# A change to a kernel

A Trainium2 kernel in raw Bass. Each change is traced through the code before it is run; then its result is given, and at the end why.

## The inputs

From the reference program:

~~~python
D_MODEL = 1024
BATCH = 1
SEQ = 256
DEPTH = 1
EPS = 1e-6
CONV_WIDTH = D_MODEL
CONV_K = 3
GDN_HEADS = 8
GDN_DK = 128
GDN_DV = 128
GDN_CONV_K = 4
GDN_CHUNK = 64
GDN_QK = GDN_HEADS * GDN_DK
GDN_VW = GDN_HEADS * GDN_DV
D_FF = 256 * ((8 * D_MODEL // 3 + 255) // 256)
FFN_CONV_K = 3
IN_SPLITS = (CONV_WIDTH, CONV_WIDTH, CONV_WIDTH, GDN_QK, GDN_QK, GDN_VW, GDN_VW, GDN_HEADS, GDN_HEADS, D_MODEL, D_MODEL)
IN_WIDTH = sum(IN_SPLITS)
N_HEADS_A = 8
HEAD_DIM_A = 64
ROPE_DIM_A = HEAD_DIM_A // 4
NOPE_DIM_A = HEAD_DIM_A - ROPE_DIM_A
KV_RANK = 128
IDX_HEADS = 8
IDX_DIM = 32
IDX_ROPE_DIM = IDX_DIM // 4
TOPK_MAX = 256
N_HEADS_B = 8
HEAD_DIM_B = 64
WIDTH_A = N_HEADS_A * HEAD_DIM_A
WIDTH_B = N_HEADS_B * HEAD_DIM_B
MIX_WIDTH = WIDTH_A + WIDTH_B
Q_BLOCK = 128
ROPE_THETA = 500000.0
PEER_HEADS = 8
N_KEYS = 128
N_EXPERTS = N_KEYS * N_KEYS
PEER_KEY_DIM = 128
PEER_TOPK = 16
PEER_CHUNK = 128
IN_COLS = sum(IN_SIZES)
_drawn_inputs = setup_inputs
def setup_inputs(seed=0):
    out = dict(first_inputs(seed))
    for name, value in second_inputs(seed + 1).items():
        if name != "x":
            out[name + "_2"] = value
    return out
def setup_inputs(seed=0):
    import zlib
    import numpy as np
    out = dict(_drawn_inputs(seed))
    spreads = {}
    factors = {'gdn_norm_g': 5.913,
     'norm_ffn_g': 3.335,
     'g_mix_2': 2.732,
     'g_kv_2': 7.882,
     'g_out_a_2': 8.0,
     'g_out_b_2': 8.0,
     'g_ffn_2': 5.813}
    for name, (base, spread) in spreads.items():
        noise = np.random.default_rng([zlib.crc32(name.encode()), seed]).standard_normal(out[name].shape)
        drawn = base * np.exp(spread * noise) if base else spread * noise
        out[name] = jnp.asarray(drawn.astype(out[name].dtype))
    for name, factor in factors.items():
        out[name] = (out[name] * factor).astype(out[name].dtype)
    return out
~~~

## The kernel

This version passes the check below. Parts that the changes do not touch are left out, as marked.

~~~python
from contextlib import ExitStack
import numpy as np
import concourse.bass as bass
from concourse import mybir
F32 = mybir.dt.float32
U32 = mybir.dt.uint32
I32 = mybir.dt.int32
ALU = mybir.AluOpType
ACT = mybir.ActivationFunctionType
AX = mybir.AxisListType
P = 128
S = 256
NT = S // P
D = 1024
KT = D // P
H = 8
EPS = 1e-6
FAR = -3e38
NOPE, ROPE, IDX, IROPE = 48, 16, 32, 8
TAKE, PK = 64, 16
THETA = 500000.0
TWO_PI = (6.28125, 0.0019350051879882812, 3.019915981956753e-07)
SLOTS, DIAGS = 12, 8
FF = 2816
FT = FF // P
BANK = 512
LEVELS = 7
BIG = 1e30
C_ID, C_ONE = 0, P
# ... lines 30 to 34 left out
C_SEL = C_NEG + NT * S
C_IOTA = C_SEL + H * P
C_END = C_IOTA + 16
# ... lines 38 to 66 left out
for _name, (_row, _n) in VEC.items():
    _done = 0
    while _done < _n:
        _m = min(_n - _done, P - (_row + _done) % P)
        VEC_PIECES.append((_name, _row + _done, _m, _done))
# ... lines 72 to 79 stand in the diff
w_up ffn_conv_w w_down norm_final_g c_2 positions_2 w_ada_2 b_ada_2 g_mix_2 w_in_2 g_kv_2 w_uk_2 w_uv_2 b_forget_2
g_out_a_2 g_out_b_2 w_out_2 g_ffn_2 w_peer_q_2 peer_keys1_2 peer_keys2_2 peer_u_2 peer_v_2 g_final_2""".split()
SEMAPHORES = """const_in vec_in x_in row_in eps_done vt_ready vt_done rt_done xn_done tr_done hTa hTd pair_ready silu_done
ab_ready ab_dve ab_act gates_done gt_ready gt_done sq_done sum_ready sqrt_done qk_done row_ready row_done qd_done
# ... lines 84 to 88 left out
wout_ready x3_done best_done soft_done eid_done gelu_done weight_done dot_done vsum_done
wuk_zero diag_done pe_used x_final final_done h2_done""".split()
class Chain:
    def __init__(self, eng, sem):
        self.eng, self.sem, self.n = eng, sem, 0
    def __call__(self, ins):
        ins.then_inc(self.sem, 1)
        self.n += 1
    def wait(self):
        self.eng.wait_ge(self.sem, self.n)
# ... lines 99 to 105 left out
def pair_table():
    names = ("h0a h0b tok0 fb0 key qb0a idx0 qb0b sc0a sc0b sc0c sc0d kb0a kb0b lg00 lg01 qa0 lg02 pT00 kn0 va0 lg03 pT01 pT02 qr0 pT03 vb0 "
# ... lines 108 to 110 left out
             "pq10 ks10a ks10b pq11 ks11a ks11b pq12 ks12a ks12b pq13 ks13a ks13b").split()
    turns = [len(range(b, PAIR0, 4)) for b in range(4)]
    table, wide, at = {}, 4, PAIR0
    for name in names:
        if name == "|":
            wide = 2
            continue
        b = at % 4 if wide == 4 else len(table) % 2
        table[name] = (at, b, turns[b])
        turns[b] += 1
# ... lines 121 to 156 stand in the diff
    return table
GATHER = slot_table()
def weight_blocks(A):
    w_in = A["w_in"][0].rearrange("(k p) n -> p k n", p=P)
    at = {"bg": 0, "cg": 1024, "xv": 2048, "q": 3072, "k": 4096, "v": 5120, "z": 6144, "ga": 7184, "gb": 8208}
    out = []
    count = {}
    def add(name, src, k, n, signal, by):
        count[signal] = count.get(signal, 0) + by
        out.append((name, src, k, n, signal, count[signal]))
    def inp(name, half):
        c = at[name] + half * BANK
        add(name, w_in[:, :, c:c + BANK], KT, BANK, "pair_ready", 2)
# ... lines 170 to 173 left out
    for half in range(2):
# ... lines 175 to 179 left out
        for half in range(2):
# ... lines 181 to 192 left out
    def until(name, src, n, signal, count):
        out.append((name, src, KT, n, signal, count))
# ... lines 195 to 200 left out
        for half in range(2):
# ... lines 202 to 219 left out
def program(nc, A, out):
    ctx = ExitStack()
    with ctx:
        def sb(name, shape, dt=F32):
            return ctx.enter_context(nc.sbuf_tensor(name, shape, dt))
        def sem(name):
            return ctx.enter_context(nc.semaphore(name))
        cst = sb("cst", [P, C_END])
        vec = sb("vec", [P, VT * P])
        x = sb("x", [P, NT, D])
        xn = sb("xn", [P, NT, D])
        hT = sb("hT", [P, KT, S])
        wr = [sb(f"wr{i}", [P, KT * BANK]) for i in range(NS)]
        small = sb("small", [H, 8, S])
        gate_par = sb("gate_par", [H, 4])
        stat = sb("stat", [P, 48])
# ... lines 236 to 244 left out
        ident = cst[:, C_ID:C_ID + P]
        ones = cst[:, C_ONE:C_ONE + P]
        def region(kb, n):
            return arena[:, kb * 256:kb * 256 + n]
# ... lines 249 to 259 left out
        DT, LT, X, XT, Vb = (heads16(62 + 8 * i) for i in range(5))
# ... lines 261 to 304 left out
        scr = [region(82, 2 * H * P).rearrange("p (f h c) -> p f h c", f=2, h=H),
               region(0, 2 * H * P).rearrange("p (f h c) -> p f h c", f=2, h=H)]
        gffn, gfin, keys = region(82, D), region(82, D), region(86, P)
        keysT = sb("keysT", [P, P])
        diag = region(90, DIAGS * P).rearrange("p (r c) -> p r c", r=DIAGS)
        cand = region(94, 2 * S).rearrange("p (h c) -> p h c", h=2)
        hot = region(96, 4 * S)
        top = region(100, 64).rearrange("p (g c) -> p g c", g=4)
        topf = region(100, 128)[:, 64:128].rearrange("p (g c) -> p g c", g=4)
        topi = arena[:, 100 * 256 + 128:100 * 256 + 192].bitcast(U32).rearrange("p (g c) -> p g c", g=4)
        best = region(100, 224)[:, 192:224]
        bpos = arena[:, 100 * 256 + 224:101 * 256].bitcast(U32)
        babu = arena[:, 101 * 256:101 * 256 + 64].bitcast(U32).rearrange("p (m c) -> p m c", m=2)
        babf = region(101, 128)[:, 64:128].rearrange("p (m c) -> p m c", m=2)
        pick = region(101, 192)[:, 128:192].rearrange("p (m c) -> p m c", m=2)
        eid = arena[:, 102 * 256:103 * 256].bitcast(U32).rearrange("p (t c) -> p t c", t=NT)
        gsoft = region(103, NT * P).rearrange("p (t c) -> p t c", t=NT)
# ... lines 322 to 332 stand in the diff
        landed = [16 * sum(2 if b[0] == "up" else 1 for b in blocks[i % NS:i + 1:NS]) for i in range(len(blocks))]
        def slot(i):
            k, n = blocks[i][2:4]
# ... lines 336 to 342 stand in the diff
        def filled(name):
            return PAIR[name][0] + 1
        def bank_of(name):
            return bank[PAIR[name][1]]
        def emptied(eng, name):
            _, b, turn = PAIR[name]
            eng.wait_ge(bank_free[b], turn + 1)
# ... lines 350 to 356 left out
        def _(sp):
            sp.dma_start(x[:, :, :], A["x"][0].rearrange("(t p) d -> p t d", p=P)).then_inc(s["x_in"], 16)
            sp.dma_start(cst[:, :], A["consts"][:, :]).then_inc(s["const_in"], 16)
            for name, row, m, r0 in VEC_PIECES:
                flat = A[name]
                while len(flat.shape) > 2:
                    flat = flat.rearrange("a b c -> (a b) c")
                if len(flat.shape) == 1:
                    flat = flat.unsqueeze(0)
                src = flat.rearrange("a (r c) -> (a r) c", c=P)
                t, r = divmod(row, P)
                sp.dma_start(vrow[r:r + m, t, :], src[r0:r0 + m, :]).then_inc(s["vec_in"], 16)
            for i, name in enumerate(("gdn_A_log", "gdn_dt_bias")):
                sp.dma_start(gate_par[:, i:i + 1], A[name].rearrange("a h -> h a")).then_inc(s["vec_in"], 16)
            sp.dma_start(gate_par[:, 3:4], A["b_forget_2"].rearrange("a h -> h a")).then_inc(s["vec_in"], 16)
# ... lines 372 to 375 left out
            for i, (name, src, k, cols, _, _) in enumerate(blocks):
                if i >= NS:
                    sp.wait_ge(s[blocks[i - NS][4]], blocks[i - NS][5])
                if name == "up":
                    for g in range(2):
                        half = slot(i)[:, :, g * 2 * P:(g + 1) * 2 * P]
                        sp.dma_start(half, src[:, :, g, :]).then_inc(w_in[i % NS], 16)
                else:
                    sp.dma_start(slot(i), src).then_inc(w_in[i % NS], 16)
                if name == "up":
                    ups += 1
                    for j in ADA_AT.get(ups - 2, ()):
                        if j >= 2:
                            sp.wait_ge(s["ada_used"], j - 1)
                        sp.dma_start(ada[j % 2], w_ada[:, :, j * BANK:(j + 1) * BANK]).then_inc(ada_in[j % 2], 16)
                if name == "tok":
                    sp.wait_ge(s["wuk_zero"], 1)
                    sp.dma_start(wuk[:, :, ROPE:], A["w_uk_2"][0]).then_inc(s["small_in"], 16)
                    sp.dma_start(wuv, A["w_uv_2"][0].rearrange("r h n -> r (h n)")).then_inc(s["small_in"], 16)
                    sp.dma_start(fbw[:, :, :], A["w_in_2"][0].rearrange("(k p) n -> p k n", p=P)[:, :, 2488:2496]).then_inc(s["small_in"], 16)
                    sp.wait_ge(s["pair_ready"], MOD0 + 9)
                    sp.dma_start(gffn, A["g_ffn_2"][0].partition_broadcast(P)).then_inc(s["ffg_in"], 16)
                    for n, key in enumerate(("peer_keys1_2", "peer_keys2_2")):
                        sp.dma_start(keys[:, n * 64:(n + 1) * 64], A[key][0]).then_inc(s["ffg_in"], 16)
                    sp.wait_ge(s["ada_used"], 12)
                    for j in range(2):
                        sp.dma_start(piece_at(j), pieces[j]).then_inc(p_in[j % 2], 16)
                if name == "wo" and blocks[i - 1][0] == "wo":
                    sp.wait_ge(s["mix_done"], 4)
                    sp.dma_start(nfg, A["norm_final_g"].partition_broadcast(P)).then_inc(s["row_in"], 16)
            for j in range(2, len(pieces)):
# ... lines 407 to 413 stand in the diff
                sp.dma_start(out[0, t * P:(t + 1) * P, :], x[:, t, :]).then_inc(s["out_done"], 16)
            sp.wait_ge(s["out_done"], 16 * NT)
        @block.tensor
        def _(pe):
            pairs = [0]
            def weights(i):
                pe.wait_ge(w_in[i % NS], landed[i])
# ... lines 421 to 510 left out
            for n in range(8):
                src, g = (vT, n) if n < 4 else (kT, n - 4)
                t, h0 = g // 2, 4 * (g % 2)
# ... lines 514 to 518 left out
            for n in range(8):
                g = n % 4
                t, h0 = g // 2, 4 * (g % 2)
# ... lines 522 to 644 left out
            at = {"tok": i, "qb": i + 1, "kb": i + 2, "qa": i + 3, "vb": i + 4, "wout": i + 5, "wpq": i + 7}
# ... lines 646 to 726 left out
                nc.tensor.matmul(o[:, :], latT, wuv, start=True, stop=True).then_inc(s["pair_ready"], 1)
# ... lines 728 to 756 left out
            def mixed(t, unit):
                br, pr = unit < 4, unit % 4
                if unit == 0:
# ... lines 760 to 762 left out
                    else:
                        for b in (2, 3):
                            pe.wait_ge(bank_free[b], max(v[2] for v in PAIR.values() if v[1] == b) + 1)
# ... lines 766 to 787 left out
            def key_scores(t, j):
                emptied(pe, f"pq{t}{j}")
                for half in range(2):
                    o = claim_bank(f"ks{t}{j}{'ab'[half]}")
                    r = slice(64 * half, 64 * half + 64)
                    for f in range(2):
                        mm = nc.tensor.matmul(o[:, f * P:(f + 1) * P], qpT[r, 2 * j + f, :], keysT[r, :], start=True, stop=True)
# ... lines 795 to 807 stand in the diff
                    pe.wait_ge(g_in[slot_of], 16 * (filling + 1))
                    pe.wait_ge(s["diag_done"], PE_AT[n] + 1)
                    for half in range(2):
                        mm = nc.tensor.matmul(bank[(6, 0)[t] + half][:, :], diag[:, PE_AT[n] % DIAGS, :],
                                              gring[slot_of][:, half * BANK:(half + 1) * BANK], start=c == 0, stop=c == P - 1)
                    mm.then_inc(s["pe_used"], 1)
            turn("h0a", 0, 0, 5)
            turn("h0b", 0, 4, 5)
            emptied(pe, "h0a")
            emptied(pe, "h0b")
# ... lines 818 to 821 left out
            nc.tensor.transpose(o[:, 0:P], keys, ident).then_inc(s["pair_ready"], 1)
# ... lines 823 to 925 left out
            for j in range(4):
                until(T_QUERY + 3 * j)
                if j == 0:
                    emptied(pe, "g1a")
                    emptied(pe, "g1b")
                peer_queries(1, j)
# ... lines 932 to 938 stand in the diff
            A_ = nc.scalar.activation
            def norm_stats(n, ready, count):
                act.wait_ge(s[ready], count)
                for t in range(NT):
                    if t:
                        chain.wait()
                    chain(A_(xn[:, t, :], x[:, t, :], ACT.Square, accum_out=stat[:, t:t + 1]))
                chain.wait()
                A_(stat[:, 4:6], stat[:, 0:2], ACT.Sqrt, scale=1.0 / D, bias=eps[:, 0:1]).then_inc(s["rt_done"], 1)
            def tile_stats(t, ready, each=2):
                act.wait_ge(s[ready], each * (t + 1))
                chain(A_(xn[:, t, :], x[:, t, :], ACT.Square, accum_out=stat[:, t:t + 1]))
                chain.wait()
                A_(stat[:, 4 + t:5 + t], stat[:, t:t + 1], ACT.Sqrt, scale=1.0 / D, bias=eps[:, 0:1]).then_inc(s["rt_done"], 1)
            def norm_evac(n, scale, bias=None):
                for b in range(2):
                    act.wait_ge(s["tr_done"], 4 * n + b + 1)
                    for f in range(2):
                        k = 2 * b + f
                        src = bank[4 + b][:, f * S:(f + 1) * S]
                        if bias is None:
                            A_(hT[:, k, :], src, ACT.Copy, scale=scale(k)).then_inc(s["hTa"], 1)
                        else:
                            A_(hT[:, k, :], src, ACT.Identity, scale=scale(k), bias=bias(k)).then_inc(s["hTa"], 1)
# ... lines 963 to 1010 left out
            for lv in range(1, LEVELS):
                for g in range(4):
                    act.wait_ge(s["lq_ready"], 4 * lv + g + 1)
                    A_(Qs[:, 4 * g:4 * g + 4, :], bank[4 + g][:, :], ACT.Copy).then_inc(s["lq_used"], 1)
            for g in range(4):
                act.wait_ge(s["u_ready"], g + 1)
                A_(u[:, 4 * g:4 * g + 4, :], bank[4 + g][:, :], ACT.Copy).then_inc(s["u_done"], 1)
            for g in range(2):
                act.wait_ge(s["w_ready"], g + 1)
                A_(wT[:, 4 * g:4 * g + 4, :], bank[g][:, :], ACT.Copy).then_inc(s["w_done"], 1)
            for g in range(2):
                act.wait_ge(s["s1_ready"], g + 1)
                A_(S1[:, 4 * g:4 * g + 4, :], bank[2 + g][:, :], ACT.Copy).then_inc(s["s1_done"], 1)
            for n in range(4):
# ... lines 1025 to 1027 left out
                A_(oT[:, 4 * g:4 * g + 4, t * P:(t + 1) * P], src, ACT.Copy).then_inc(s["o_done"], 1)
                A_(sq.rearrange("p (h s) -> p h s", h=H)[:, 4 * g:4 * g + 4, t * P:(t + 1) * P], src,
                   ACT.Square).then_inc(s["osq_done"], 1)
# ... lines 1031 to 1038 left out
            for m in range(UPS):
                if m == UPS - 1:
                    for r in range(8):
                        src = bank[(MOD0 + r) % 4][:, :]
                        act.wait_ge(s["pair_ready"], MOD0 + r + 1)
                        A_(modb[:, r // 2, (r % 2) * BANK:(r % 2 + 1) * BANK], src, ACT.Copy).then_inc(bank_free[(MOD0 + r) % 4], 1)
# ... lines 1045 to 1048 left out
            def turn_evac(name, t, scale, bias=None):
                act.wait_ge(s["pair_ready"], filled(name))
# ... lines 1051 to 1059 left out
            def copy_bank(name, dst, cols, scale=1.0, func=ACT.Copy, first=0, free=True):
                act.wait_ge(s["pair_ready"], filled(name))
# ... lines 1062 to 1073 left out
            def latent_stats(t):
# ... lines 1075 to 1077 left out
                A_(stat[:, 10 + t:11 + t], stat[:, 8 + t:9 + t], ACT.Sqrt, scale=1.0 / P, bias=eps[:, 0:1]).then_inc(s["lat_rt"], 1)
# ... lines 1079 to 1092 left out
            def exps(t, unit):
                br, pr = int(unit < 4), unit % 4
                emptied(act, f"lg{t}{unit}")
                for f, h in enumerate(att_heads(pr)):
# ... lines 1097 to 1099 left out
                    A_(part, part, ACT.Exp, scale=-1.0, bias=amax[:, m:m + 1], accum_out=ssum[:, c:c + 1]).then_inc(s["exp_done"], 1)
            def copy_turned(t, unit):
                ring = (4, 2)[t]
                act.wait_ge(s["pair_ready"], filled(f"pT{t}{unit}"))
                if unit >= ring:
                    act.wait_ge(s["pv_ready"], UNITS * t + unit - ring + 1)
                A_(pTs[t][:, unit % ring, :], bank_of(f"pT{t}{unit}")[:, 0:2 * (t + 1) * P], ACT.Copy).then_inc(empties(f"pT{t}{unit}"), 1)
            def branch_stats(t, br):
                c = 2 * t + 1 - br
                act.wait_ge(s["orow_done"], c + 1)
                chain(A_(rls[0].rearrange("p r u s -> p (r u s)")[:, 0:BANK], xn[:, t, br * BANK:(br + 1) * BANK], ACT.Square,
                         accum_out=stat[:, 16 + c:17 + c]))
                chain.wait()
                A_(stat[:, 20 + c:21 + c], stat[:, 16 + c:17 + c], ACT.Sqrt, scale=1.0 / BANK, bias=eps[:, 0:1]).then_inc(s["oss_done"], 1)
            def copy_rows(t):
                act.wait_ge(s["xn_done"], 10 + 4 * t)
                A_(h2[t], xn[:, t, :], ACT.Copy).then_inc(s["h2_done"], 1)
            def copy_peer(t, j):
                copy_bank(f"pq{t}{j}", qpT[:, 2 * j:2 * j + 2, :], 2 * P)
# ... lines 1119 to 1154 stand in the diff
            tile_stats(1, "x2_done")
            tile_stats(1, "fin_done", 1)
            copy_bank("tok0", tokp, 440)
# ... lines 1158 to 1162 left out
            for j in range(4):
                copy_bank(f"sc0{'abcd'[j]}", rls[0][:, j, :, :], 2 * P, scale=IDX ** -0.5, func=ACT.Relu)
# ... lines 1165 to 1201 left out
            soften(0)
# ... lines 1203 to 1206 left out
            def copy_relu(j):
                if j >= 2:
                    act.wait_ge(s["score_used"], 4 + j - 1)
                copy_bank(f"sc1{'abcd'[j]}", rls[1][:, j % 2, :, :], 2 * S, scale=IDX ** -0.5, func=ACT.Relu)
            copy_relu(0)
# ... lines 1212 to 1218 stand in the diff
            copy_bank("kn1", ka[:, :, P:S], BANK)
            copy_bank("va1", va[:, 1, :], BANK)
            copy_bank("vb1", vb[:, 1, :], BANK)
            for step in range(UNITS + 1):
                until(att_tick(step) + 1)
                if step == 1:
                    copy_bank("qr1", qa, BANK)
                if step >= 1:
                    copy_turned(1, step - 1)
                if step < UNITS:
                    exps(1, step)
                if step == 6:
# ... lines 1231 to 1236 left out
            tile_stats(1, "x3_done")
            until(T_QUERY - 1)
            copy_bank("g1a", hT[:, 0:4, P:S], BANK)
            copy_rows(1)
            for j in range(4):
                until(T_QUERY + 3 * j + 1)
# ... lines 1243 to 1249 stand in the diff
            chain = Chain(dve, s["dve_chain"])
            V = nc.vector
            def norm_rows(n):
                dve.wait_ge(s["rt_done"], n + 1)
                chain(V.reciprocal(stat[:, 6:8], stat[:, 4:6]))
                chain.wait()
                for t in range(NT):
                    V.tensor_scalar(xn[:, t, :], x[:, t, :], stat[:, 6 + t:7 + t], None, ALU.mult).then_inc(s["xn_done"], 1)
            def norm_evac(n, scale, bias=None):
                for b in range(2, 4):
                    dve.wait_ge(s["tr_done"], 4 * n + b + 1)
                    for f in range(2):
                        k = 2 * b + f
                        V.tensor_scalar(hT[:, k, :], bank[4 + b][:, f * S:(f + 1) * S], scale(k),
                                        bias(k) if bias else None, ALU.mult,
                                        ALU.add if bias else ALU.bypass).then_inc(s["hTd"], 1)
# ... lines 1266 to 1297 left out
            first, last = slice(0, 12), slice(12, 24)
# ... lines 1299 to 1346 left out
            for n, buf in ((0, qT), (1, kT)):
                flat = buf.rearrange("p f s -> p (f s)")
                for b in range(4):
# ... lines 1350 to 1353 left out
                    V.tensor_tensor(flat[:, c], flat[:, c], rn[:, c], ALU.mult).then_inc(s["qk_done"], 1)
# ... lines 1355 to 1401 left out
            for n in range(8):
                g = n % 4
                t, h0 = g // 2, 4 * (g % 2)
                dve.wait_ge(s["tok_ready"], n + 1)
                src = bank[4 + g][:, :].rearrange("p (h c) -> p h c", h=4)
                if n < 4:
                    scale, dst = Gtok[:, t, H + h0:H + h0 + 4], Vb[:, 4 * g:4 * g + 4, :]
                elif t == 0:
                    scale, dst = DT[:, h0:h0 + 4, P - 1], Kd[:, h0:h0 + 4, :]
                else:
                    scale, dst = kbs[:, h0:h0 + 4], Kb[:, h0:h0 + 4, :]
# ... lines 1413 to 1444 left out
            flat, zflat = oT.rearrange("p f s -> p (f s)"), zT.rearrange("p f s -> p (f s)")
# ... lines 1446 to 1479 left out
            for m in range(UPS):
# ... lines 1481 to 1500 left out
                if m == UPS - 2:
# ... lines 1502 to 1505 left out
                    V.scalar_tensor_tensor(out=modc[:, 1, :], in0=src[:, KT:2 * KT], scalar=1.0, in1=vec[:, c:c + KT],
                                           op0=ALU.add, op1=ALU.mult).then_inc(bank_free[(MOD0 + 8) % 4], 1)
            def finish_block(t):
# ... lines 1509 to 1517 left out
                V.tensor_scalar(xn[:, t, :], x[:, t, :], stat[:, 6 + t:7 + t], None, ALU.mult).then_inc(s["xn_done"], 1)
            def turn_evac(name, t):
                dve.wait_ge(s["pair_ready"], filled(name))
# ... lines 1521 to 1526 left out
            def rotate(t, buf, heads, half, at):
# ... lines 1528 to 1537 left out
                V.tensor_tensor(x2, tmp[2], tmp[3], ALU.add).then_inc(s["rope_done"], 1)
            def rotate_tok(t):
# ... lines 1540 to 1550 left out
                V.tensor_scalar(latn, tokp[:, 0:P], stat[:, 12 + t:13 + t], None, ALU.mult).then_inc(s["lat_done"], 1)
# ... lines 1552 to 1554 left out
            def forget_logits(t):
                c = slice(t * P, (t + 1) * P)
                dve.wait_ge(s["pair_ready"], filled(f"fb{t}"))
# ... lines 1558 to 1563 left out
            def forget_sums(t):
# ... lines 1565 to 1569 left out
                V.tensor_tensor_scan(small[:, 6, c], ones[0:H, :], small[:, 5, c], 0.0 if t == 0 else small[:, 6, P - 1:P],
                                     ALU.mult, ALU.add).then_inc(s["cum_done"], 1)
# ... lines 1572 to 1605 left out
            def mask_logits(t, unit):
                ring, n, name = (4, 2)[t], (t + 1) * P, f"lg{t}{unit}"
                dve.wait_ge(s["pair_ready"], filled(name))
                if unit >= ring:
                    dve.wait_ge(s["pair_ready"], filled(f"pT{t}{unit - ring}"))
# ... lines 1611 to 1627 left out
            def branch_norm(t, br):
# ... lines 1629 to 1634 left out
                V.tensor_scalar(part, part, stat[:, 24 + c:25 + c], None, ALU.mult).then_inc(s["xn_done"], 1)
            def gain_evac(t):
                name, c = f"ma{t}", VEC["g_out_a_2"][0]
                dve.wait_ge(s["pair_ready"], filled(name))
                V.tensor_tensor(hT[:, 0:4, t * P:(t + 1) * P], bank_of(name)[:, :].rearrange("p (k c) -> p k c", k=4),
                                vec[:, c:c + 4].unsqueeze(2).to_broadcast([P, 4, P]), ALU.mult).then_inc(empties(name), 1)
            def gated_add(t, ready, counts, gate, done, banks):
                for n in range(2):
                    c = slice(n * BANK, (n + 1) * BANK)
                    dve.wait_ge(s[ready], counts[n])
                    chain(V.tensor_tensor(gated[:, n, :], bank[banks[n]][:, :], modb[:, gate, c], ALU.mult))
                    chain.wait()
                    V.tensor_tensor(x[:, t, c], x[:, t, c], gated[:, n, :], ALU.add).then_inc(s[done], 1)
            def peer_rows(t):
                dve.wait_ge(s["x3_done"], 2 * t + 2)
                inverse_root(t, 8 + t)
                for n in range(2):
                    c = slice(n * BANK, (n + 1) * BANK)
                    chain(V.scalar_tensor_tensor(out=xn[:, t, c], in0=x[:, t, c], scalar=stat[:, 6 + t:7 + t],
                                                 in1=modb[:, 2, c], op0=ALU.mult, op1=ALU.mult))
                    chain.wait()
                    V.tensor_tensor(xn[:, t, c], xn[:, t, c], modb[:, 1, c], ALU.add).then_inc(s["xn_done"], 1)
            def peer_evac(t):
                name = f"g{t}b"
# ... lines 1659 to 1723 stand in the diff
                chain.wait()
                dve.wait_ge(s["gelu_done"], head + 1)
                V.scalar_tensor_tensor(out=wgt[:, t, cols], in0=gsoft[:, t, cols], scalar=stat[:, 40 + h:41 + h], in1=wgt[:, t, cols],
                                       op0=ALU.mult, op1=ALU.mult).then_inc(s["weight_done"], 1)
            def finish(t):
                dve.wait_ge(s["x_final"], 2 * t + 2)
                inverse_root(t, 10 + t)
                dve.wait_ge(s["fin_row_in"], 16)
                V.scalar_tensor_tensor(out=x[:, t, :], in0=x[:, t, :], scalar=stat[:, 6 + t:7 + t], in1=gfin,
                                       op0=ALU.mult, op1=ALU.mult).then_inc(s["final_done"], 1)
            dotted = [0]
            def until(tick):
                while dotted[0] < min(tick, SETS):
# ... lines 1737 to 1753 stand in the diff
            finish_block(0)
            turn_evac("h0b", 0)
            finish_block(1)
# ... lines 1757 to 1762 left out
            chain(V.scalar_tensor_tensor(out=modb[:, 2, :], in0=modb[:, 2, :], scalar=1.0, in1=gffn, op0=ALU.add, op1=ALU.mult))
            dve.wait_ge(s["pair_ready"], filled("key"))
# ... lines 1765 to 1789 left out
            branch_norm(0, 0)
            gain_evac(0)
            gated_add(0, "wout_ready", (1, 2), 0, "x3_done", (6, 7))
# ... lines 1793 to 1799 stand in the diff
            until(4)
            index_sum(1, 0)
            index_sum(1, 1)
# ... lines 1803 to 1836 left out
            until(T_QUERY - 1)
            peer_evac(1)
            until(SETS)
# ... lines 1840 to 1846 stand in the diff
                    ins = V.tensor_scalar(vacc, gring[slot_of], wgt[:, t, c:c + 1], None, ALU.mult)
                else:
                    dve.wait_ge(s["vsum_done"], i)
                    ins = V.scalar_tensor_tensor(out=vacc, in0=gring[slot_of], scalar=wgt[:, t, c:c + 1], in1=vacc,
                                                 op0=ALU.mult, op1=ALU.add)
                ins.then_inc(s["vsum_done"], 1)
            dve.wait_ge(s["vsum_done"], len(ON_DVE))
            chain(V.tensor_tensor(vacc, vacc, modb[:, 3, :], ALU.mult))
            chain.wait()
            chain(V.tensor_tensor(x[:, 1, :], x[:, 1, :], vacc, ALU.add))
            chain.wait()
            gated_add(1, "pe_used", (len(ON_PE), len(ON_PE)), 3, "x_final", (0, 1))
            finish(1)
        @block.gpsimd
        def _(pool):
# ... lines 1862 to 1886 left out
            for m in range(UPS):
                p = up_pair(m, 1)
                pool.wait_ge(s["up_silu"], m + 1)
                pool.wait_ge(bank_free[p % 4], p // 4 + 1)
# ... lines 1891 to 1897 stand in the diff
                    pool.wait_ge(s["wout_ready"], 2)
                elif g == 4:
# ... lines 1900 to 1913 stand in the diff
                        pool.wait_ge(s["vsum_done"], ON_DVE.index(m) + 1)
                    else:
                        pool.wait_ge(s["pe_used"], PE_AT[m] + 1)
                G.indirect_dma_start(gring[slot_of], None, A["peer_u_2" if phase == "u" else "peer_v_2"][0],
                                     bass.IndirectOffsetOnAxis(ap=eid[:, t, c:c + 1], axis=0)).then_inc(g_in[slot_of], 16)
# ... lines 1919 to 1932 left out
~~~

## The check

Each version is built for the chip and then run in the instruction-level simulator with its race detector on. The run must end, and the outputs must be finite and agree with the reference within bounds. A version can fail by a data race, a semaphore race, a deadlock, NaN or inf, wrong values, a read of memory that it has not written, or a refusal by the build. The simulator fills memory that was never written with NaN and refuses most reads of bytes that still belong to an earlier tile.

## Change 1, to the kernel above

~~~diff
--- before.py
+++ after.py
@@ -72,8 +72,6 @@
         _done += _m
 VEC_DMAS = len(VEC_PIECES) + 4
 SETS = NT * P
-LAG = 16
-TICK = 19
 NS = 3
 UPS = FT // 2
 INPUTS = """x norm_mix_g w_in conv_a_w gdn_conv_w gdn_A_log gdn_dt_bias gdn_norm_g w_a_out w_b_out w_o norm_ffn_g
@@ -121,36 +119,36 @@
         at += 1
     return table
 PAIR = pair_table()
-ROUTES = [(0, 0, 1), (0, 1, 1), (0, 2, 1), (0, 3, 1), (0, 4, 2), (0, 6, 2), (1, 0, 2), (1, 2, 2), (1, 4, 2), (1, 6, 2)]
-ROUTE_AT = [None, 0, 8, 24, 40, 72, 104, 136, 168, 200]
-ON_DVE = (237, 240, 243, 246, 249, 252)
+ON_DVE = (234, 237, 240, 243, 246, 249, 252)
 ON_PE = [n for n in range(SETS) if n not in ON_DVE]
 PE_AT = {n: i for i, n in enumerate(ON_PE)}
 MOD0 = 44 + 2 * (UPS - 1)
 def up_pair(m, g):
     return 44 + 2 * m + g + (9 if m == UPS - 1 else 0)
 ADA_AT = {1: [0], 2: [1, 2], 3: [3], 4: [4, 5], 5: [6], 6: [7, 8], 7: [9], 8: [10, 11]}
-WIDER = 224
-def u_at(n):
-    return n if n < LAG else 2 * n - LAG
-def v_at(n):
-    return 2 * n + LAG + 1 if n < SETS - LAG else n + SETS
-def gather_at(g):
-    if g < LAG:
-        return "u", g
-    if g >= 2 * SETS - LAG:
-        return "v", g - SETS
-    return ("u", (g + LAG) // 2) if (g - LAG) % 2 == 0 else ("v", (g - LAG - 1) // 2)
+def lag(n):
+    return PK + min(max((n - 40) // 8, 0), 8)
+def behind(n):
+    return min(max(n - lag(n), 0), SETS)
+def gather_order():
+    order, v = [], 0
+    for n in range(SETS):
+        while v < behind(n):
+            order.append(("v", v))
+            v += 1
+        order.append(("u", n))
+    return order + [("v", n) for n in range(v, SETS)]
+ORDER = gather_order()
+PLACE = {who: g for g, who in enumerate(ORDER)}
+JOIN = {SLOTS: 1, 192: 10}
 def slot_table():
-    slots, table, held = [], [], {}
+    free, table, held, known = list(range(SLOTS)), [], {}, SLOTS
     for g in range(2 * SETS):
-        if g < SLOTS:
-            i = g
-        elif WIDER <= g < WIDER + 4:
-            i = SLOTS + g - WIDER
-        else:
-            i = slots[g - (SLOTS if g < WIDER else SLOTS + 4)]
-        slots.append(i)
+        for _ in range(JOIN.get(g, 0)):
+            free.insert(known - SLOTS if g == SLOTS else known - SLOTS - 1, known)
+            known += 1
+        i = free.pop(0)
+        free.append(i)
         turn, before = held.get(i, (0, None))
         table.append((i, turn, before))
         held[i] = (turn + 1, g)
@@ -322,11 +320,11 @@
         dots = region(104, NT * P).rearrange("p (t c) -> p t c", t=NT)
         wgt = region(105, NT * P).rearrange("p (t c) -> p t c", t=NT)
         gated = region(66, 2 * BANK).rearrange("p (r n) -> p r n", r=2)
-        vacc = xn[:, 0, :]
+        vacc = region(4, D)
         s = {n: sem(n) for n in SEMAPHORES}
         ada_in = [sem(f"ada_in{i}") for i in range(2)]
         w_in = [sem(f"w_in{i}") for i in range(NS)]
-        g_in = [sem(f"g_in{i}") for i in range(SLOTS + 4)]
+        g_in = [sem(f"g_in{i}") for i in range(SLOTS + sum(JOIN.values()))]
         p_in = [sem(f"p_in{i}") for i in range(2)]
         bank_free = [sem(f"bank_free{i}") for i in range(4)]
         blocks = weight_blocks(A)
@@ -336,7 +334,8 @@
             return wr[i % NS][:, 0:k * n].rearrange("p (k n) -> p k n", k=k)
         pieces = weight_pieces(A)
         wpq0 = next(i for i, b in enumerate(blocks) if b[0] == "wpq")
-        gring = [wr[(wpq0 + i // 4 - 1) % NS][:, (i % 4) * D:(i % 4 + 1) * D] for i in range(SLOTS)] + [region(50 + 4 * i, D) for i in range(4)]
+        gring = [wr[(wpq0 + i // 4 - 1) % NS][:, (i % 4) * D:(i % 4 + 1) * D] for i in range(SLOTS)]
+        gring += [xn[:, 0, :]] + [region(kb0, D) for kb0 in (50, 54, 58, 62, 8, 12, 19, 23, 70, 74)]
         def piece_at(j):
             n = pieces[j].shape[2]
             return piece[j % 2][:, 0:KT * n].rearrange("p (k n) -> p k n", k=KT)
@@ -407,7 +406,7 @@
                 signal, count = PIECE_DONE[j - 2]
                 sp.wait_ge(s[signal], count)
                 sp.dma_start(piece_at(j), pieces[j]).then_inc(p_in[j % 2], 16)
-            sp.wait_ge(s["eid_done"], 6)
+            sp.wait_ge(s["eid_done"], H)
             sp.dma_start(gfin, A["g_final_2"].partition_broadcast(P)).then_inc(s["fin_row_in"], 16)
             for t in range(NT):
                 sp.wait_ge(s["final_done"], t + 1)
@@ -795,13 +794,13 @@
                     mm.then_inc(s["pair_ready"], 1)
             summed = [0]
             def until(tick):
-                while summed[0] < min(tick - TICK, SETS):
+                while summed[0] < behind(tick - 3):
                     n = summed[0]
                     summed[0] += 1
                     if n in ON_DVE:
                         continue
                     t, c = divmod(n, P)
-                    slot_of, filling, _ = GATHER[v_at(n)]
+                    slot_of, filling, _ = GATHER[PLACE["v", n]]
                     if n == P:
                         emptied(pe, "ks13a")
                         emptied(pe, "ks13b")
@@ -932,7 +931,7 @@
                 until(T_QUERY + 3 * j + 1)
                 key_scores(1, j)
             assert pairs[0] == PAIR0 + len(PAIR)
-            until(SETS + TICK)
+            until(2 * SETS)
         @block.scalar
         def _(act):
             chain = Chain(act, s["act_chain"])
@@ -1119,36 +1118,38 @@
             def copy_scores(t, j):
                 for half in range(2):
                     copy_bank(f"ks{t}{j}{'ab'[half]}", scr[t][:, half, 2 * j:2 * j + 2, :], 2 * P)
-            def soften(r):
-                t, h0, nh = ROUTES[r]
-                mine = gsoft[:, t, h0 * PK:(h0 + nh) * PK]
-                act.wait_ge(s["best_done"], r + 1)
+            def soften(head):
+                t, h = divmod(head, H)
+                mine = gsoft[:, t, h * PK:(h + 1) * PK]
+                act.wait_ge(s["best_done"], head + 1)
                 A_(mine, mine, ACT.Exp).then_inc(s["soft_done"], 1)
             def activate(head):
                 t, h = divmod(head, H)
                 cols = slice(h * PK, (h + 1) * PK)
                 act.wait_ge(s["dot_done"], (head + 1) * PK)
                 A_(wgt[:, t, cols], dots[:, t, cols], ACT.Gelu).then_inc(s["gelu_done"], 1)
-            laid = [0]
+            laid, ticks = [0], [0]
             def until(tick):
-                while laid[0] < min(tick - TICK + 1, SETS):
-                    n = laid[0]
-                    laid[0] += 1
-                    t, c = divmod(n, P)
-                    if n % PK == 0:
-                        head = n // PK
+                while ticks[0] < tick:
+                    m = ticks[0]
+                    ticks[0] += 1
+                    head = m // PK - 1
+                    if m % PK == 1 and 0 <= head < 2 * H:
                         activate(head)
-                        for r, (rt, h0, nh) in enumerate(ROUTES):
-                            if r >= 2 and rt * H + h0 == head + 2:
-                                soften(r)
-                    if n == P + 8:
-                        tile_stats(0, "x_final")
-                    if n in ON_DVE:
-                        continue
-                    act.wait_ge(s["weight_done"], n // PK + 1)
-                    if PE_AT[n] >= DIAGS:
-                        act.wait_ge(s["pe_used"], PE_AT[n] - DIAGS + 1)
-                    A_(diag[:, PE_AT[n] % DIAGS, :], ident, ACT.Copy, scale=wgt[:, t, c:c + 1]).then_inc(s["diag_done"], 1)
+                        if head + 1 < 2 * H:
+                            soften(head + 1)
+                    while laid[0] < behind(m - 2):
+                        n = laid[0]
+                        laid[0] += 1
+                        t, c = divmod(n, P)
+                        if n == P + 16:
+                            tile_stats(0, "x_final")
+                        if n in ON_DVE:
+                            continue
+                        act.wait_ge(s["weight_done"], n // PK + 1)
+                        if PE_AT[n] >= DIAGS:
+                            act.wait_ge(s["pe_used"], PE_AT[n] - DIAGS + 1)
+                        A_(diag[:, PE_AT[n] % DIAGS, :], ident, ACT.Copy, scale=wgt[:, t, c:c + 1]).then_inc(s["diag_done"], 1)
             tile_stats(0, "x2_done")
             tile_stats(0, "fin_done", 1)
             turn_evac("h0a", 0, mod_scale, mod_shift)
@@ -1212,7 +1213,6 @@
             copy_relu(1)
             copy_k(1, 0)
             copy_k(1, 1)
-            soften(1)
             copy_relu(2)
             copy_relu(3)
             copy_bank("qa1", qtok, BANK, scale=0.125)
@@ -1243,7 +1243,7 @@
                 copy_peer(1, j)
                 until(T_QUERY + 3 * j + 2)
                 copy_scores(1, j)
-            until(SETS + TICK)
+            until(2 * SETS)
             tile_stats(1, "x_final")
         @block.vector
         def _(dve):
@@ -1659,65 +1659,76 @@
                 dve.wait_ge(s["pair_ready"], filled(name))
                 V.tensor_copy(hT[:, 4:8, t * P:(t + 1) * P],
                               bank_of(name)[:, :].rearrange("p (k c) -> p k c", k=4)).then_inc(empties(name), 1)
-            def sixteen(rows_of, top_v, top_i, each):
-                for at in range(2):
-                    for g in each:
-                        chain(V.max(top_v(g)[:, 8 * at:8 * at + 8], rows_of(g)))
+            def route(head, step):
+                t, h = divmod(head, H)
+                cols = slice(h * PK, (h + 1) * PK)
+                halves = range(2)
+                first, second = slice(0, 8), slice(8, PK)
+                sums = cand[:, 0, :]
+                flat = [hot[:, half * S:(half + 1) * S].rearrange("p (j a) -> p j a", a=PK) for half in halves]
+                def scores(half):
+                    return scr[t][:, half, h, :]
+                if step == 0:
+                    emptied(dve, f"ks{t}{h // 2}a")
+                    emptied(dve, f"ks{t}{h // 2}b")
+                    for half in halves:
+                        chain(V.max(top[:, half, first], scores(half)))
                     chain.wait()
-                    for g in each:
-                        chain(V.max_index(top_i(g)[:, 8 * at:8 * at + 8], top_v(g)[:, 8 * at:8 * at + 8], rows_of(g)))
-                    if at == 0:
-                        chain.wait()
-                        for g in each:
-                            chain(V.match_replace(rows_of(g), top_v(g)[:, 0:8], rows_of(g), FAR))
+                    for half in halves:
+                        chain(V.max_index(topi[:, half, first], top[:, half, first], scores(half)))
                     chain.wait()
-            def route(r):
-                t, h0, nh = ROUTES[r]
-                cols = slice(h0 * PK, (h0 + nh) * PK)
-                pc = nh * PK
-                for j in range(h0 // 2, (h0 + nh + 1) // 2):
-                    emptied(dve, f"ks{t}{j}a")
-                    emptied(dve, f"ks{t}{j}b")
-                sixteen(lambda g: scr[t][:, g // nh, h0 + g % nh, :], lambda g: top[:, g, :], lambda g: topi[:, g, :], range(2 * nh))
-                chain(V.tensor_copy(topf[:, 0:2 * nh, :], topi[:, 0:2 * nh, :]))
-                sums = cand[:, 0:nh, :].rearrange("p h (a b) -> p h a b", a=PK)
-                chain(V.tensor_tensor(sums, top[:, 0:nh, :].unsqueeze(3).to_broadcast([P, nh, PK, PK]),
-                                      top[:, nh:2 * nh, :].unsqueeze(2).to_broadcast([P, nh, PK, PK]), ALU.add))
-                chain.wait()
-                b3 = best[:, 0:pc].rearrange("p (h k) -> p h k", h=nh)
-                p3 = bpos[:, 0:pc].rearrange("p (h k) -> p h k", h=nh)
-                sixteen(lambda h: cand[:, h, :], lambda h: b3[:, h, :], lambda h: p3[:, h, :], range(nh))
-                V.tensor_tensor(gsoft[:, t, cols].rearrange("p (h k) -> p h k", h=nh), b3, b3[:, :, 0:1].to_broadcast([P, nh, PK]),
-                                ALU.subtract).then_inc(s["best_done"], 1)
-                chain(V.tensor_scalar(babu[:, 0, 0:pc], bpos[:, 0:pc], 4, None, ALU.logical_shift_right))
-                chain(V.tensor_scalar(babu[:, 1, 0:pc], bpos[:, 0:pc], 15, None, ALU.bitwise_and))
-                chain.wait()
-                chain(V.tensor_copy(babf[:, :, 0:pc], babu[:, :, 0:pc]))
-                chain.wait()
-                iota = cst[:, C_IOTA:C_IOTA + PK]
-                flats = [hot[:, half * pc * PK:(half + 1) * pc * PK] for half in range(2)]
-                for half in range(2):
-                    chain(V.tensor_tensor(flats[half].rearrange("p (j a) -> p j a", a=PK),
-                                          babf[:, half, 0:pc].unsqueeze(2).to_broadcast([P, pc, PK]),
-                                          iota.unsqueeze(1).to_broadcast([P, pc, PK]), ALU.is_equal))
-                chain.wait()
-                for half in range(2):
-                    four = flats[half].rearrange("p (h k a) -> p h k a", h=nh, k=PK)
-                    chain(V.tensor_tensor(four, four, topf[:, half * nh:(half + 1) * nh, :].unsqueeze(2)
-                                          .to_broadcast([P, nh, PK, PK]), ALU.mult))
-                chain.wait()
-                for half in range(2):
-                    chain(V.tensor_reduce(pick[:, half, 0:pc], flats[half].rearrange("p (j a) -> p j a", a=PK), AX.X, ALU.add))
-                chain.wait()
-                chain(V.scalar_tensor_tensor(out=pick[:, 0, 0:pc], in0=pick[:, 0, 0:pc], scalar=float(P),
-                                             in1=pick[:, 1, 0:pc], op0=ALU.mult, op1=ALU.add))
-                chain.wait()
-                V.tensor_copy(eid[:, t, cols], pick[:, 0, 0:pc]).then_inc(s["eid_done"], 1)
+                if step == 1:
+                    for half in halves:
+                        chain(V.match_replace(scores(half), top[:, half, first], scores(half), FAR))
+                    chain.wait()
+                    for half in halves:
+                        chain(V.max(top[:, half, second], scores(half)))
+                    chain.wait()
+                if step == 2:
+                    for half in halves:
+                        chain(V.max_index(topi[:, half, second], top[:, half, second], scores(half)))
+                    chain(V.tensor_tensor(sums.rearrange("p (a b) -> p a b", a=PK), top[:, 0, :].unsqueeze(2).to_broadcast([P, PK, PK]),
+                                          top[:, 1, :].unsqueeze(1).to_broadcast([P, PK, PK]), ALU.add))
+                    chain.wait()
+                    chain(V.tensor_copy(topf[:, 0:2, :], topi[:, 0:2, :]))
+                if step == 3:
+                    chain(V.max(best[:, first], sums))
+                    chain.wait()
+                    chain(V.max_index(bpos[:, first], best[:, first], sums))
+                    chain.wait()
+                    chain(V.match_replace(sums, best[:, first], sums, FAR))
+                    chain.wait()
+                if step == 4:
+                    chain(V.max(best[:, second], sums))
+                    chain.wait()
+                    chain(V.max_index(bpos[:, second], best[:, second], sums))
+                    V.tensor_scalar(gsoft[:, t, cols], best[:, 0:PK], best[:, 0:1], None, ALU.subtract).then_inc(s["best_done"], 1)
+                    chain.wait()
+                    chain(V.tensor_scalar(babu[:, 0, 0:PK], bpos[:, 0:PK], 4, None, ALU.logical_shift_right))
+                    chain(V.tensor_scalar(babu[:, 1, 0:PK], bpos[:, 0:PK], 15, None, ALU.bitwise_and))
+                    chain.wait()
+                if step == 5:
+                    chain(V.tensor_copy(babf[:, :, 0:PK], babu[:, :, 0:PK]))
+                    chain.wait()
+                    iota = cst[:, C_IOTA:C_IOTA + PK].unsqueeze(1).to_broadcast([P, PK, PK])
+                    for half in halves:
+                        chain(V.tensor_tensor(flat[half], babf[:, half, 0:PK].unsqueeze(2).to_broadcast([P, PK, PK]), iota, ALU.is_equal))
+                    chain.wait()
+                    for half in halves:
+                        chain(V.tensor_tensor(flat[half], flat[half], topf[:, half, :].unsqueeze(1).to_broadcast([P, PK, PK]), ALU.mult))
+                    chain.wait()
+                if step == 6:
+                    for half in halves:
+                        chain(V.tensor_reduce(pick[:, half, 0:PK], flat[half], AX.X, ALU.add))
+                    chain.wait()
+                    chain(V.scalar_tensor_tensor(out=pick[:, 0, 0:PK], in0=pick[:, 0, 0:PK], scalar=float(P), in1=pick[:, 1, 0:PK],
+                                                 op0=ALU.mult, op1=ALU.add))
+                    chain.wait()
+                    V.tensor_copy(eid[:, t, cols], pick[:, 0, 0:PK]).then_inc(s["eid_done"], 1)
             def expert_weights(head):
                 t, h = divmod(head, H)
                 cols = slice(h * PK, (h + 1) * PK)
-                r = next(r for r, (rt, h0, nh) in enumerate(ROUTES) if rt == t and h0 <= h < h0 + nh)
-                dve.wait_ge(s["soft_done"], r + 1)
+                dve.wait_ge(s["soft_done"], head + 1)
                 chain(V.tensor_reduce(stat[:, 32 + h:33 + h], gsoft[:, t, cols], AX.X, ALU.add))
                 chain.wait()
                 chain(V.reciprocal(stat[:, 40 + h:41 + h], stat[:, 32 + h:33 + h]))
@@ -1737,17 +1748,19 @@
                     n = dotted[0]
                     dotted[0] += 1
                     t, c = divmod(n, P)
-                    if n in ROUTE_AT:
-                        route(ROUTE_AT.index(n))
-                    if n >= LAG + 2 and n % PK == 2:
+                    if n < 7:
+                        route(1, n)
+                    elif PK <= n + 1 and (n + 1) // PK < 2 * H - 1 and (n + 1) % PK < 7:
+                        route((n + 1) // PK + 1, (n + 1) % PK)
+                    if n > PK and n % PK == 3:
                         expert_weights(n // PK - 1)
-                    if n == P + 20:
+                    if n == P + 36:
                         gated_add(0, "pe_used", (P, P), 3, "x_final", (6, 7))
-                    if n == P + 32:
+                    if n == P + 52:
                         finish(0)
                     if c == 0:
                         dve.wait_ge(s["h2_done"], t + 1)
-                    slot_of, filling, _ = GATHER[u_at(n)]
+                    slot_of, filling, _ = GATHER[PLACE["u", n]]
                     dve.wait_ge(g_in[slot_of], 16 * (filling + 1))
                     V.tensor_tensor_reduce(gring[slot_of], h2[t], gring[slot_of], 1.0, 0.0, ALU.mult, ALU.add,
                                            dots[:, t, c:c + 1]).then_inc(s["dot_done"], 1)
@@ -1793,7 +1806,8 @@
             peer_rows(0)
             peer_evac(0)
             rotate_tok(1)
-            route(0)
+            for step in range(7):
+                route(0, step)
             forget_logits(1)
             until(2)
             forget_sums(1)
@@ -1840,7 +1854,7 @@
             expert_weights(2 * H - 1)
             for i, n in enumerate(ON_DVE):
                 t, c = divmod(n, P)
-                slot_of, filling, _ = GATHER[v_at(n)]
+                slot_of, filling, _ = GATHER[PLACE["v", n]]
                 dve.wait_ge(g_in[slot_of], 16 * (filling + 1))
                 dve.wait_ge(s["weight_done"], n // PK + 1)
                 if i == 0:
@@ -1891,7 +1905,7 @@
                 G.tensor_tensor(act_ffn[:, 2 * m:2 * m + 2, :], sg[:, m % 2, :, :], raw2[:, (2 * m + 1) % 4, :, :],
                                 ALU.mult).then_inc(s["act_done"], 1)
             for g in range(2 * SETS):
-                phase, n = gather_at(g)
+                phase, n = ORDER[g]
                 t, c = divmod(n, P)
                 slot_of, _, before = GATHER[g]
                 if g == 0:
@@ -1900,14 +1914,14 @@
                     pool.wait_ge(s["pair_ready"], filled("pq01"))
                 elif g == 8:
                     pool.wait_ge(s["pair_ready"], filled("pq03"))
-                elif g == WIDER:
-                    pool.wait_ge(s["pair_ready"], filled("pq13"))
-                if phase == "u":
-                    for r, (rt, h0, nh) in enumerate(ROUTES):
-                        if n == rt * P + h0 * PK:
-                            pool.wait_ge(s["eid_done"], r + 1)
+                elif g == SLOTS:
+                    pool.wait_ge(s["h2_done"], 1)
+                elif g in JOIN:
+                    pool.wait_ge(s["pair_ready"], filled("ks13b"))
+                if phase == "u" and n % PK == 0:
+                    pool.wait_ge(s["eid_done"], n // PK + 1)
                 if before is not None:
-                    held, m = gather_at(before)
+                    held, m = ORDER[before]
                     if held == "u":
                         pool.wait_ge(s["dot_done"], m + 1)
                     elif m in ON_DVE:
~~~

### Trace

1. The hunks in order.
- Constants: `LAG` and `TICK` go.
- Tables: `ROUTES`, `ROUTE_AT`, `WIDER`, `u_at`, `v_at` and `gather_at` give way to `lag`, `behind`, `ORDER`, `PLACE` and `JOIN = {SLOTS: 1, 192: 10}`. `ON_DVE` gains 234. `slot_table` becomes a rotating free list.
- Buffers: `vacc` moves from `xn[:, 0, :]` to `region(4, D)`; `g_in` has 12 + 11 = 23 semaphores; `gring` gains `xn[:, 0, :]` and now has ten regions.
- SP: the wait before `gfin` becomes `eid_done` ≥ 8.
- PE: `until` sums `behind(tick - 3)` sets and ends at `until(2 * SETS)`.
- ACT: `soften` per head; `until` counts ticks; `tile_stats(0, "x_final")` moves from set P + 8 to P + 16; `soften(1)` goes from the prologue.
- DVE: `route(head, step)` in seven steps; `expert_weights` at n % 16 == 3; `gated_add` at P + 36; `finish(0)` at P + 52.
- Pool: `ORDER`, new join waits, and per-head `eid_done` waits.

2. Slot table. For g = 0..11 the slots are 0..11. At g = 12, `free.insert(0, 12)` puts slot 12 in front, so g = 12 takes it. At g = 192 `known` is 13, and the inserts at 0..9 place slots 13..22 in front. The total of 23 equals the lengths of `gring` (12 + 1 + 10) and `g_in`. No index overruns.

3. Do the first trips deadlock? `behind(16)` = 0 and `behind(17)` = 1, so u0..u16 sit at g = 0..16, v0 at 17, u17 at 18 and u19 at 22. With 13 slots, g = 30 (u23) waits for v0. v0 needs `diag_done`, hence `weight_done` ≥ 1. ACT activates head 0 at m = 17. DVE runs `expert_weights(0)` before dot 19, and ACT lays v0 at m = 19. u19 itself waits only for g = 9. The first trip closes.

4. A middle trip: n = 100 has lag 23, `behind` 77 and place 177. Its predecessor is g = 164, which is u93. The latest v it needs is about v70, while PE at tick 101 has done `behind(98)` = 75. Supply stays ahead of demand.

5. Routing schedule. `route(1, n)` runs at n = 0..6, head 2 at n = 15..21, and head 15 at n = 223..229. u16 needs `eid_done` 2 and u240 needs 16, and both are produced earlier. `soften(1)` at m = 17 needs `best_done` 2, made at n = 4. `soften(15)` at m = 241 needs 16, made at n = 227. Head 8 starts at n = 111, after the old 104, so its `emptied` wait is no earlier than before. These counts agree.

6. Within `route`, step 1 replaces the first eight values after step 0's `max_index` has been waited for. Step 2 leaves `topf` and the second `max_index` without a wait between those two? `chain.wait()` stands between them, and step 5's `chain.wait()` covers `topf` before the multiply. Step 4's `gsoft` subtraction follows the wait on neither `max`? A `chain.wait()` follows `V.max(best[:, second], sums)` and precedes it. Closed.

7. The wait at g = 192. u108 has place 108 + 84 = 192, and Pool waits for `filled("ks13b")`. PE reaches that fill after its tick T_QUERY + 10, which needs `behind(T_QUERY + 7)` v sets from those placed below g = 192 (v0..v83). T_QUERY is left out, so this hang cannot be decided from the printed lines.

8. Slot 12 is `xn[:, 0, :]`. Who else touches it? At g = 12, `pool.wait_ge(s["h2_done"], 1)` orders the first gather after `A_(h2[t], xn[:, t, :], ACT.Copy)`, and g = 8 already waited for `pq03`. The start looks covered.

9. What about later writers? `tile_stats` contains `A_(xn[:, t, :], x[:, t, :], ACT.Square, accum_out=...)`, which writes the full elementwise output. ACT's new `until` still calls `tile_stats(0, "x_final")` at n == P + 16 = 144. That writes `xn[:, 0, :]`, now a live gather slot. Formerly only `vacc`, used at the end, shared this buffer.

10. Does the rotation leave slot 12 idle then? It is used at g = 12 + 13k up to 181. The ten insertions at 192 push its next use to 204, then every 23: 227, 250, 273, 296, 319, 342. For n ≥ 104, u n is at 2n − 24 and v k at 2k + 25. Thus g = 296 is u160, g = 319 is v147, and g = 342 is u183.

11. When does the Square run? `act.wait_ge(s["x_final"], 2)` is met by `gated_add(0, ...)`, which DVE issues before dot 164. By then dot 160 has been issued on DVE, and `gated_add` itself waits only for PE's sum and its chain, so the u160 tenancy is nearly spent.

12. When is v147 gathered? Its predecessor is u160, so Pool waits for `dot_done` ≥ 161 and then issues the DMA into slot 12. Earlier Pool entries need consumers such as v135 (g = 295 is the predecessor of 318), whose diagonals ACT lays before set 144. Nothing in this chain depends on the Square. ACT in turn waits for `x_final`, never `g_in[12]` or anything from Pool after g = 319.

13. Hence the v147 DMA write and the Square write to the same 1024 columns of every partition have no path in either direction. The Trainium skill's overview says engines run in parallel and are ordered only by semaphores, and its DMA page gives a completed semaphore as the proof that data landed. Neither connects these two writes.

14. Effect on values: ACT lays v147's diagonal after the Square, so PE reads slot 12 after it. If the row landed first, it has been overwritten by squares of `x`, finite but wrong. That is the consequence; the unordered pair comes first.

15. Remaining places. `region(4, D)` lies in `scr[1]` (kb 0 to 8); `vacc` is written by DVE after all routing on the same engine, with chain waits between. Slots 62..66 stop where `gated` starts at 66. Some other region owners are left out and stay undecided. `gfin` at 82 overlays `scr[0]`, and `eid_done` ≥ 8 follows head 7, the last t = 0 route. `ON_DVE` has seven entries, and `ON_PE` and `PE_AT` follow from it.

16. Weighing: the race on `xn[:, 0, :]` between ACT's Square and the slot 12 gather follows from printed lines on every schedule. The hang at g = 192 is only possible, and wrong values would follow from the race. The forecast is a data race.

Verdict before the run: it fails with a data race (chance of passing: 5 in 100).

### Result

The version failed with a data race.

~~~text
RaceCondition: Single-core race (core 0)
WRITE(xn) without proper synchronization with prior op WRITE(xn) that updates g_in12 to 320, but this WRITE only waited on g_in12 >= 304. The prior op is SDMA packets on SWDGE queue 0 (qPoolDynamic) engines 0,1,2,3,4,5,6,7,8,9,10,11,12,13,14,15 (#320 on engine 0).
Prior Instruction I-9693 :  PL DMACopy out=[dt.float32@xn_set:[[2048, 128], [1, 1024]]] in=[dt.float32@in_peer_v_2_set:[[1024, 16384], [1, 1024]], dt.uint32@arena_set+26259:[[28160, 128], [1, 1]], R[Pool_last_index_9691]] queue=qPoolDynamic mode=Copy oob_is_err=True cce_op=AluOpType.bypass single_packet=False ant_dge_precooked=False  update:S[g_in12]+=16
Current Instruction I-5148 : ACT Activation wait:S[x_final]>=2 out=[dt.float32@xn_set:[[2048, 128], [1, 1024]], dt.float32@stat_set:[[48, 128], [1, 1]]] in=[dt.float32@x_set:[[2048, 128], [1, 1024]], 0, 1, 0] func=ActivationFunctionType.Square  update:S[act_chain]++1
~~~

## Trying a fix

Steps 9 to 13 found it: current I-5148 is `tile_stats(0, "x_final")`, whose Square writes `xn[:, 0, :]`; prior I-9693 is v147's gather, the twentieth filling of slot 12, which takes `g_in12` to 320. The Square is known only to follow 304.

~~~diff
--- before.py
+++ after.py
@@ -945,7 +945,7 @@
                 chain.wait()
                 A_(stat[:, 4:6], stat[:, 0:2], ACT.Sqrt, scale=1.0 / D, bias=eps[:, 0:1]).then_inc(s["rt_done"], 1)
-            def tile_stats(t, ready, each=2):
+            def tile_stats(t, ready, each=2, spare=None):
                 act.wait_ge(s[ready], each * (t + 1))
-                chain(A_(xn[:, t, :], x[:, t, :], ACT.Square, accum_out=stat[:, t:t + 1]))
+                chain(A_(xn[:, t if spare is None else spare, :], x[:, t, :], ACT.Square, accum_out=stat[:, t:t + 1]))
                 chain.wait()
                 A_(stat[:, 4 + t:5 + t], stat[:, t:t + 1], ACT.Sqrt, scale=1.0 / D, bias=eps[:, 0:1]).then_inc(s["rt_done"], 1)
@@ -1144,5 +1144,5 @@
                         t, c = divmod(n, P)
                         if n == P + 16:
-                            tile_stats(0, "x_final")
+                            tile_stats(0, "x_final", spare=1)
                         if n in ON_DVE:
                             continue
~~~

The Square's elementwise output is never read, so it may go to `xn[:, 1, :]`, which is no gather slot. Set 144 is laid at m = 171, likely after `copy_rows(1)` and the tile 1 scores, whose `pair_ready` waits cover PE's reads. The later tile 1 Square follows it on ACT behind chain waits. No wait or count changes. The message names slot 12's twentieth filling, which suggests the join at 192 does not hang. The left-out owners of the arena regions remain a risk. Chance of passing: 80 in 100.

The patched version passed the check.

The run confirms that the redirected dump and its new place raise no complaint in the simulator; on a chip it was not run. The patch cures the fault: the Square no longer writes a gather slot, slot 12 keeps its tenancy, and no wait is added. The forecast calls it only likely that the Square follows `copy_rows(1)`, but the printed waits settle this for a run that ends. DVE waits for `h2_done` ≥ 2 before dot 128, and so before the `gated_add` that gives `x_final`. If ACT reached the Square before `copy_rows(1)`, the two engines would wait for each other. Pool's wait for `filled("ks13b")` before u108 likewise puts PE's tile 1 reads before the Square. The final tile 1 Square already writes there and needs no mending.

## Why change 1 failed

The Trainium skill's overview agrees that engines synchronize only through semaphores. In the passing kernel no gather wrote `xn[:, 0, :]`, so the Square met no DMA there. A chip could be harmed: if the row lands first, PE sums squares of `x` (not run).

The trace in hindsight. Steps 9 to 13 decided it: the Square's full output, the slot 12 tenancy and the missing order.

Step 9 is false in "Formerly only `vacc`, used at the end, shared this buffer": `norm_rows`, `branch_stats`, `peer_rows`, `copy_rows` and the Square itself also used `xn[:, 0, :]`. The conclusion survives, since of these only the Square at `x_final` touches the slot after its first gather.

Step 7's open hang at g = 192 rested on the left-out T_QUERY. The patched version keeps that wait and ends, so it does not hang in the simulator. The region owners left undecided in step 15 likewise raised no complaint there.

To carry over. When a scratch buffer becomes a ring slot, list every remaining reader and writer of it, including the unused elementwise output of an activation kept for its `accum_out`. Check that each is ordered against the slot's fills, and that each writer is also ordered against the reads of those fills.
